# A change to a kernel

A Trainium2 kernel in Tile for eight cores. Each change is traced through the code before it is run; then its result is given, and at the end why.

## The reference

~~~python
import math
import jax
import jax.numpy as jnp
from jax import lax
import numpy as np
D_MODEL = 1024
BATCH = 1
SEQ = 1024
DEPTH = 1
D_INNER = 2 * D_MODEL
D_ATTN = D_INNER // 2
D_SSM = D_INNER - D_ATTN
SB_HEAD_DIM = 64
SB_HEADS = D_ATTN // SB_HEAD_DIM
SSM_HEAD_DIM = 64
SSM_HEADS = D_SSM // SSM_HEAD_DIM
SSM_GROUPS = 2
SSM_STATE = 128
CONV_WIDTH = 4
SSD_CHUNK = 128
Q_BLOCK = 128
NORM_EPS = 1e-6
D_XBC = D_SSM + 2 * SSM_GROUPS * SSM_STATE
D_PROJ = 4 * D_ATTN + D_XBC + SSM_HEADS + D_SSM
DT_MIN = 1e-3
DT_MAX = 1e-1
kernel_name = "hybrid_stickbreak_ssd_layer"
def rms_norm(x, gain):
    xf = x.astype(jnp.float32)
    y = xf * lax.rsqrt(jnp.mean(xf * xf, axis=-1, keepdims=True) + NORM_EPS)
    return (y * gain.astype(jnp.float32)).astype(x.dtype)
def stick_breaking_attention(q, k, v):
    seq = q.shape[1]
    scale = q.shape[-1] ** -0.5
    outs = []
    for blk in range(seq // Q_BLOCK):
        start = blk * Q_BLOCK
        end = start + Q_BLOCK
        z = jnp.einsum("bqhd,bkhd->bhqk", q[:, start:end], k[:, :end]).astype(jnp.float32) * scale
        t_idx = start + jnp.arange(Q_BLOCK)[:, None]
        s_idx = jnp.arange(end)[None, :]
        mask = s_idx < t_idx
        log_beta = jax.nn.log_sigmoid(z)
        log_one_minus = jnp.where(mask, jax.nn.log_sigmoid(-z), 0.0)
        tail = lax.cumsum(log_one_minus, axis=3, reverse=True) - log_one_minus
        weights = jnp.exp(jnp.where(mask, log_beta + tail, -jnp.inf))
        outs.append(jnp.einsum("bhqk,bkhd->bqhd", weights.astype(v.dtype), v[:, :end]))
    return jnp.concatenate(outs, axis=1)
def causal_depthwise_conv(u, w, b):
    ch = u.shape[-1]
    y = lax.conv_general_dilated(
        u, w[:, None, :].astype(u.dtype), window_strides=(1,),
        padding=[(CONV_WIDTH - 1, 0)], dimension_numbers=("NWC", "WIO", "NWC"),
        feature_group_count=ch)
    return y + b.astype(u.dtype)
def ssd_scan(xs, dt, a, b_in, c_in, d_skip):
    bsz, seq, nh, hp = xs.shape
    ng, ns = b_in.shape[-2:]
    hpg = nh // ng
    nc = seq // SSD_CHUNK
    cl = SSD_CHUNK
    xf = xs.astype(jnp.float32)
    xdt = (xf * dt[..., None]).reshape(bsz, nc, cl, ng, hpg, hp)
    bc = b_in.astype(jnp.float32).reshape(bsz, nc, cl, ng, ns)
    cc = c_in.astype(jnp.float32).reshape(bsz, nc, cl, ng, ns)
    log_decay = (dt * a).reshape(bsz, nc, cl, ng, hpg).transpose(0, 1, 3, 4, 2)
    a_cum = jnp.cumsum(log_decay, axis=-1)
    causal = jnp.tril(jnp.ones((cl, cl), dtype=bool))
    seg = a_cum[..., :, None] - a_cum[..., None, :]
    decay = jnp.exp(jnp.where(causal, seg, -jnp.inf))
    cb = jnp.einsum("bclgn,bcsgn->bcgls", cc, bc)
    y_diag = jnp.einsum("bcgrls,bcsgrp->bclgrp", cb[:, :, :, None] * decay, xdt)
    decay_to_end = jnp.exp(a_cum[..., -1:] - a_cum)
    chunk_states = jnp.einsum("bclgn,bcgrl,bclgrp->bcgrpn", bc, decay_to_end, xdt)
    chunk_decay = jnp.exp(a_cum[..., -1])
    def step(h, inp):
        st, dec = inp
        return h * dec[..., None, None] + st, h
    h0 = jnp.zeros((bsz, ng, hpg, hp, ns), jnp.float32)
    _, prev = lax.scan(step, h0, (jnp.moveaxis(chunk_states, 1, 0), jnp.moveaxis(chunk_decay, 1, 0)))
    prev = jnp.moveaxis(prev, 0, 1)
    y_off = jnp.einsum("bclgn,bcgrpn,bcgrl->bclgrp", cc, prev, jnp.exp(a_cum))
    y = (y_diag + y_off).reshape(bsz, seq, nh, hp)
    return y + xf * d_skip.astype(jnp.float32)[:, None]
def setup_float32(seed: int = 0) -> dict:
    key = jax.random.key(0)
    ks = jax.random.split(key, 16)
    f = jnp.float32
    nrm = jax.random.normal
    x = nrm(ks[0], (BATCH, SEQ, D_MODEL), f)
    c = nrm(ks[1], (BATCH, D_MODEL), f)
    w_ada = nrm(ks[2], (DEPTH, D_MODEL, 3 * D_MODEL), f) * D_MODEL ** -0.5
    b_ada = 0.02 * nrm(ks[3], (DEPTH, 3 * D_MODEL), f)
    norm_in_gain = 1.0 + 0.1 * nrm(ks[4], (DEPTH, D_MODEL), f)
    w_in = nrm(ks[5], (DEPTH, D_MODEL, D_PROJ), f) * D_MODEL ** -0.5
    conv_w = nrm(ks[6], (DEPTH, CONV_WIDTH, D_XBC), f) * CONV_WIDTH ** -0.5
    conv_b = 0.02 * nrm(ks[7], (DEPTH, D_XBC), f)
    dt0 = jnp.exp(jax.random.uniform(ks[8], (DEPTH, SSM_HEADS), f, math.log(DT_MIN), math.log(DT_MAX)))
    dt_bias = dt0 + jnp.log(-jnp.expm1(-dt0))
    a_log = jnp.log(jax.random.uniform(ks[9], (DEPTH, SSM_HEADS), f, 1.0, 16.0))
    d_skip = 1.0 + 0.1 * nrm(ks[10], (DEPTH, SSM_HEADS), f)
    sb_norm_gain = 1.0 + 0.1 * nrm(ks[11], (DEPTH, D_ATTN), f)
    ssm_norm_gain = 1.0 + 0.1 * nrm(ks[12], (DEPTH, D_SSM), f)
    w_out = nrm(ks[13], (DEPTH, D_INNER, D_MODEL), f) * D_INNER ** -0.5
    norm_f_gain = 1.0 + 0.1 * nrm(ks[14], (D_MODEL,), f)
    return {"x": x, "c": c, "w_ada": w_ada, "b_ada": b_ada, "norm_in_gain": norm_in_gain,
            "w_in": w_in, "conv_w": conv_w, "conv_b": conv_b, "dt_bias": dt_bias,
            "a_log": a_log, "d_skip": d_skip, "sb_norm_gain": sb_norm_gain,
            "ssm_norm_gain": ssm_norm_gain, "w_out": w_out, "norm_f_gain": norm_f_gain}
def reference_float32(x, c, w_ada, b_ada, norm_in_gain, w_in, conv_w, conv_b, dt_bias, a_log,
              d_skip, sb_norm_gain, ssm_norm_gain, w_out, norm_f_gain):
    bsz, seq, _ = x.shape
    splits = [D_ATTN, 2 * D_ATTN, 3 * D_ATTN, 4 * D_ATTN, 4 * D_ATTN + D_XBC,
              4 * D_ATTN + D_XBC + SSM_HEADS]
    c_act = jax.nn.silu(c)
    for layer in range(DEPTH):
        mod = c_act @ w_ada[layer] + b_ada[layer]
        shift, scale, gate = jnp.split(mod, 3, axis=-1)
        h = rms_norm(x, norm_in_gain[layer]) * (1.0 + scale[:, None, :]) + shift[:, None, :]
        proj = h @ w_in[layer]
        q, k, v, z_attn, xbc, dt_raw, z_ssm = jnp.split(proj, splits, axis=-1)
        o = stick_breaking_attention(
            q.reshape(bsz, seq, SB_HEADS, SB_HEAD_DIM),
            k.reshape(bsz, seq, SB_HEADS, SB_HEAD_DIM),
            v.reshape(bsz, seq, SB_HEADS, SB_HEAD_DIM)).reshape(bsz, seq, D_ATTN)
        y_attn = rms_norm(o, sb_norm_gain[layer]) * jax.nn.silu(z_attn)
        xbc = jax.nn.silu(causal_depthwise_conv(xbc, conv_w[layer], conv_b[layer]))
        xs, b_ssm, c_ssm = jnp.split(xbc, [D_SSM, D_SSM + SSM_GROUPS * SSM_STATE], axis=-1)
        dt = jax.nn.softplus((dt_raw + dt_bias[layer]).astype(jnp.float32))
        a = -jnp.exp(a_log[layer].astype(jnp.float32))
        y = ssd_scan(xs.reshape(bsz, seq, SSM_HEADS, SSM_HEAD_DIM), dt, a,
                     b_ssm.reshape(bsz, seq, SSM_GROUPS, SSM_STATE),
                     c_ssm.reshape(bsz, seq, SSM_GROUPS, SSM_STATE), d_skip[layer])
        y = y.reshape(bsz, seq, D_SSM).astype(x.dtype)
        y_ssm = rms_norm(y * jax.nn.silu(z_ssm), ssm_norm_gain[layer])
        mixed = jnp.concatenate([y_attn, y_ssm], axis=-1) @ w_out[layer]
        x = x + gate[:, None, :] * mixed
    return rms_norm(x, norm_f_gain)
_drawn_inputs = setup_float32
def setup_float32(seed=0):
    import zlib
    import numpy as np
    out = dict(_drawn_inputs(seed))
    spreads = {}
    factors = {'conv_b': 7.982, 'd_skip': 4.35}
    for name, (base, spread) in spreads.items():
        noise = np.random.default_rng([zlib.crc32(name.encode()), seed]).standard_normal(out[name].shape)
        drawn = base * np.exp(spread * noise) if base else spread * noise
        out[name] = jnp.asarray(drawn.astype(out[name].dtype))
    for name, factor in factors.items():
        out[name] = (out[name] * factor).astype(out[name].dtype)
    return out
def setup_inputs():
    return {k: jnp.asarray(v).astype(jnp.bfloat16) for k, v in setup_float32(0).items()}
def reference(**inputs):
    out = reference_float32(**{k: v.astype(jnp.float32) for k, v in inputs.items()})
    return jax.tree.map(lambda v: v.astype(jnp.bfloat16), out)
~~~

## The kernel

This version passes the check below. Parts that the changes do not touch are left out, as marked.

~~~python
from concourse import mybir, bass
BF = mybir.dt.bfloat16
F = mybir.dt.float32
ACT = mybir.ActivationFunctionType
OP = mybir.AluOpType
G = [list(range(8))]
NEG = -30000.0
EPS = 1e-6
PIECES = ((0, 512), (512, 256), (768, 256))
def input_shard_spec():
    ax = ("core_a", "core_b", "hbm")
    return {
        "w_ada": (None, None, ax),
        "b_ada": (None, ax),
        "dt_bias": (None, ax),
        "a_log": (None, ax),
        "d_skip": (None, ax),
        "sb_norm_gain": (None, ax),
        "ssm_norm_gain": (None, ax),
    }
def kernel(tc, ins, outs):
    nc = tc.nc
    out = outs[0]
    x, w_in = ins["x"], ins["w_in"]
    with tc.sbuf_pool(name="const", bufs=1) as cp, tc.sbuf_pool(name="work", bufs=2) as wp, \
            tc.psum_pool(name="zps", bufs=2) as zp, tc.psum_pool(name="mps", bufs=2) as mp, \
            tc.psum_pool(name="ops", bufs=1) as op_:
        def mm_bank(name="mm"):
            return mp.tile([128, 512], F, name=name, tag="mm")
        def T(shape, dt, name):
            return cp.tile(shape, dt, name=name)
        def load(eng, t, src):
            eng.dma_start(out=t, in_=src)
# ... lines 34 to 52 left out
        W = {}
        def loadw(name, off, width=128, tile_=None, lo=0):
            t = tile_ or T([128, 8, width], BF, "w" + name)
            load(nc.sync, t[:, :, lo:lo + width], w_r[:, :, bass.ds(off, width)])
            W[name] = t
# ... lines 58 to 66 left out
        def memv(t, v=0.0):
            nc.vector.memset(t, v)
# ... lines 69 to 85 left out
        def sel(name, in0, steps, shape=(128, 128), dtype=BF):
            t = T(list(shape), dtype, name)
            nc.gpsimd.memset(t[:], in0)
            for cmp, fill, base, cm, pat in steps:
                nc.gpsimd.affine_select(out=t[:], in_=t[:], compare_op=cmp, fill=fill, base=base,
                                        pattern=[[pat, shape[1]]], channel_multiplier=cm)
            return t
        ident = sel("ident", 0.0, [(OP.not_equal, 1.0, 0, 1, -1)])
        mhalf = T([128, 8], F, "mhalf")
# ... lines 95 to 99 left out
        def rest_consts():
            for h in range(2):
                for odd in range(2):
                    b = 64 * (1 - h) + 32 * odd
                    t = kaug[h][b:b + 32, :, :]
                    nc.gpsimd.affine_select(out=t, in_=t, compare_op=OP.is_gt, fill=0.0, base=odd,
                                            pattern=[[-1, 8], [0, 128]], channel_multiplier=2)
# ... lines 107 to 126 left out
        def square(t, on_act):
            junk = wp.tile([128, 1024], BF, name="junk", tag="junk")
            if on_act:
                nc.scalar.activation(out=junk[:], in_=xt[t][:], func=ACT.Square, accum_out=ssq[:, t:t + 1])
            else:
                nc.vector.scalar_tensor_tensor(out=junk[:], in0=xt[t][:], scalar=1.0, in1=xt[t][:], op0=OP.mult,
                                               op1=OP.mult, accum_out=ssq[:, t:t + 1])
        def scale(t):
            nc.vector.tensor_scalar(out=xt[t][:], in0=xt[t][:], scalar1=rstd[:, t:t + 1], scalar2=None, op0=OP.mult)
        def root(t):
            ms = wp.tile([128, 1], F, name="ms", tag="ms")
            nc.vector.tensor_scalar(out=ms[:], in0=ssq[:, t:t + 1], scalar1=1.0 / 1024, scalar2=EPS, op0=OP.mult, op1=OP.add)
            nc.gpsimd.tensor_tensor(out=rstd[:, t:t + 1], in0=ms[:], in1=mhalf[:, 0:1], op=OP.pow)
# ... lines 140 to 153 left out
        def transposes(half, mid=None):
            tp = [zp.tile([128, 4, 512], BF, name="tp", tag="z") for _ in range(2)]
            tps[half] = tp
            for t in range(4):
                for k in KORD:
                    nc.tensor.transpose(tp[k // 4][:, k % 4, t * 128:(t + 1) * 128], xt[half * 4 + t][:, k * 128:(k + 1) * 128], ident[:])
                if mid and t == 1:
                    mid()
        KORD = (0, 4, 1, 5, 2, 6, 3, 7)
        def modulate(half):
            for k in KORD:
                dst = hT[:, k, 4 + half * 512:4 + (half + 1) * 512]
                src = tps[half][k // 4][:, k % 4, :]
                if k < 4:
                    nc.vector.tensor_scalar(out=dst, in0=src, scalar1=gA[:, k:k + 1], scalar2=shift[:, k:k + 1],
                                            op0=OP.mult, op1=OP.add)
                else:
                    nc.scalar.activation(out=dst, in_=src, func=ACT.Identity, scale=gA[:, k:k + 1], bias=shift[:, k:k + 1])
        warm = op_.tile([128, 512], F, name="warm", tag="o")
# ... lines 173 to 175 left out
        def mod_proj():
            for j in range(3):
                for k in range(8):
                    nc.tensor.matmul(mps[:, j:j + 1], lhsT=wada[:, k, j * 128:(j + 1) * 128], rhs=cact[:, k:k + 1],
                                     start=(k == 0), stop=False)
                nc.tensor.matmul(mps[:, j:j + 1], lhsT=bada[0:1, j * 128:(j + 1) * 128], rhs=ones1[0:1, 0:1],
                                 start=False, stop=True)
            nc.tensor.transpose(ngp[:], vec1[:], ident[0:8, 0:8])
        ngp = mp.tile([128, 8], BF, name="ngp", tag="mm")
# ... lines 185 to 187 left out
        inc = cca.remote_dma_broadcast_einops(ag[:], mod[:], remote_sem=cca.sems[0], repeat="R p f -> S p R f")
        cca.wait_inc(cca.sems[0], inc, acquire=[ag[:]])
        for t in range(4, 8):
            load(nc.sync, xt[t][:], x[0, t * 128:(t + 1) * 128, :])
# ... lines 192 to 210 left out
        vps = mp.tile([128, 32], BF, name="vps", tag="mm")
# ... lines 212 to 221 left out
        def hs(k, half):
            return hT[:, k, 4 + half * 512:4 + (half + 1) * 512]
        def proj_cm(name, half, tag=None):
            ps = op_.tile([128, 512], F, name="pj", tag=tag) if tag else mm_bank()
            for i, k in enumerate(KORD):
                nc.tensor.matmul(ps[:], lhsT=W[name][:, k, :], rhs=hs(k, half), start=(i == 0), stop=(i == 7))
            return ps
        xsc = T([128, 1024], BF, "xsc")
        gz = {n: T([128, 1024], BF, "g" + n) for n in ("zs", "za")}
        def xs_half(half):
            ps = proj_cm("xs", half)
            nc.scalar.copy(out=raw[:, 4 + half * 512:516 + half * 512], in_=ps[:])
        def zs_half(half):
            ps = proj_cm("zs", half)
            nc.scalar.activation(out=gz["zs"][:, half * 512:(half + 1) * 512], in_=ps[:], func=ACT.Silu)
        def conv(dst, src, b, bias):
            n = dst.shape[-1]
            nc.vector.tensor_scalar(out=dst, in0=src[:, 1:1 + n], scalar1=vt[:, b:b + 1], scalar2=vt[:, bias:bias + 1],
                                    op0=OP.mult, op1=OP.add)
            for tap in range(1, 4):
                nc.vector.scalar_tensor_tensor(out=dst, in0=src[:, 1 + tap:1 + tap + n], scalar=vt[:, b + tap:b + tap + 1],
                                               in1=dst, op0=OP.mult, op1=OP.add)
        def conv_xs(half):
            conv(xsc[:, half * 512:(half + 1) * 512], raw[:, half * 512:half * 512 + 516], 0, 12)
        def silu_xs(half):
            sl = slice(half * 512, (half + 1) * 512)
            nc.scalar.activation(out=xsc[:, sl], in_=xsc[:, sl], func=ACT.Silu)
# ... lines 249 to 257 left out
        dtr = T([128, 8, 2], F, "dtr")
        def do_v(t0, n):
            ps = mm_bank()
            for i in range(n):
                t = t0 + i
                for k in range(8):
                    nc.tensor.matmul(ps[:, i * 130:i * 130 + 130], lhsT=hT[:, k, 4 + t * 128:4 + (t + 1) * 128], rhs=wv[:, k, :],
                                     start=(k == 0), stop=(k == 7))
            pv_ = ps[:, 0:n * 130].rearrange("p (t c) -> p t c", c=130)
            (nc.scalar.copy if t0 else nc.vector.tensor_copy)(out=vz[:, t0:t0 + n, :], in_=pv_[:, :, 0:128])
            (nc.scalar.copy if t0 else nc.vector.tensor_copy)(out=dtr[:, t0:t0 + n, :], in_=pv_[:, :, 128:130])
        do_v(0, 3)
        pv = nc.vector.partition_id()
# ... lines 271 to 280 left out
        for i, n in enumerate(("B", "C")):
            bp = mm_bank()
            for k in range(8):
                nc.tensor.matmul(bp[:, 0:260], lhsT=W[n][:, k, :], rhs=hbc[:, k, :], start=(k == 0), stop=(k == 7))
# ... lines 285 to 289 left out
        nc.scalar.activation(out=bcv[:], in_=bcv[:], func=ACT.Silu)
        inc = cca.remote_dma_broadcast_einops(bcr[:], bcv[:].rearrange("p a f -> p (a f)"), remote_sem=cca.sems[1],
                                              repeat="R p f -> S p R f")
        cca.wait_inc(cca.sems[1], inc, acquire=[bcr[:]])
        coll_a.__exit__(None, None, None)
        wout = T([128, 16, 1024], BF, "wout")
        wo_src = ins["w_out"][0, :, :].rearrange("(k p) n -> p k n", p=128)
        for i in range(4):
            nc.scalar.copy(out=wout[:, i * 4, 0:1], in_=bcv[:, 1, 0:1])
        for i in range(4):
            load(nc.sync, wout[:, i * 4:(i + 1) * 4, :], wo_src[:, i * 4:(i + 1) * 4, :])
        geo = {}
        for pc, (t0, n) in enumerate(PIECES):
            m = n // 8
            g = 128 // m
            geo[pc] = (t0, n, m, g, 1024 // g)
        xown, gfin, gate2 = {}, {}, {}
        def out_operands():
            for pc in range(3):
                t0, n, m, g, cw = geo[pc]
                xo = T([128, cw], BF, f"xown{pc}")
                xown[pc] = xo
                for gi in range(g):
                    load(nc.sync, xo[gi * m:(gi + 1) * m, :], x[0, bass.ds(ps_ * m + t0, m), gi * cw:(gi + 1) * cw])
                if m not in gfin:
                    gf = T([128, cw], BF, f"gfin{m}")
                    gfin[m] = gf
                    for gi in range(g):
                        load(nc.sync, gf[gi * m:(gi + 1) * m, :], ins["norm_f_gain"][gi * cw:(gi + 1) * cw].partition_broadcast(m))
        out_operands()
        def BC(i, cidx):
            return bcg[:, cidx // 2, i, (cidx % 2) * 128:(cidx % 2 + 1) * 128]
        gate = xt[1]
        pair = {}
        def make_gate():
            for hf in range(2):
                gps = op_.tile([128, 512], F, name="gps", tag="y" if hf else "o")
                for i in range(4):
                    k = hf * 4 + i
                    nc.tensor.matmul(gps[:, i * 128:(i + 1) * 128], lhsT=gbf[:, k:k + 1].to_broadcast([128, 128]), rhs=ident[:],
                                     start=True, stop=True)
                nc.scalar.copy(out=gate[:, hf * 512:(hf + 1) * 512], in_=gps[:])
        def fold_gate(lo, hi):
            for i in range(lo, hi):
                nc.gpsimd.tensor_tensor(out=wout[:, i, :], in0=wout[:, i, :], in1=gate[:], op=OP.mult)
        def make_pairs():
            for m in (64, 32):
                g = 128 // m
                e = T([128, m], F, f"pe{m}")
                nc.gpsimd.tensor_tensor(out=e[:], in0=ident[:, 0:m], in1=ident[:, m:2 * m], op=OP.add)
                for gi in range(2, g):
                    nc.gpsimd.tensor_tensor(out=e[:], in0=e[:], in1=ident[:, gi * m:(gi + 1) * m], op=OP.add)
                pr = T([128, g, m], F, f"pair{m}")
                nc.gpsimd.tensor_copy(out=pr[:], in_=e[:].unsqueeze(1).to_broadcast([128, g, m]))
                pair[m] = pr
        def make_gate2():
            for m in (64, 32):
                g = 128 // m
                cw = 1024 // g
                g2 = T([128, cw], BF, f"gate2_{m}")
                gate2[m] = g2
                for gi in range(g):
                    nc.gpsimd.tensor_copy(out=g2[gi * m:(gi + 1) * m, :], in_=gate[gi * m:(gi + 1) * m, gi * cw:(gi + 1) * cw])
        btok = T([128, 8, 128], BF, "btok")
        xdt = T([128, 8, 2, 64], BF, "xdt")
# ... lines 355 to 367 left out
        def prep_x():
            xps = mp.tile([128, 8, 128], BF, name="xps", tag="mm")
            for cidx in range(8):
                nc.tensor.transpose(xps[:, cidx, :], xsc[:, cidx * 128:(cidx + 1) * 128], ident[:])
            nc.vector.tensor_tensor(out=xdt[:].rearrange("p c h d -> p (c h) d"), in0=xps[:].rearrange("p c (h d) -> p (c h) d", h=2),
                                    in1=dt[:].rearrange("p c h -> p (c h)").unsqueeze(2).to_broadcast([128, 16, 64]), op=OP.mult)
        def take_b():
            nc.vector.tensor_copy(out=bcg[:].rearrange("p r a f -> p r (a f)"), in_=bcr[:, bass.ds(pvg * 4, 4), :])
        def prep_b():
            bps = mp.tile([128, 8, 128], BF, name="bps", tag="mm")
            for cidx in range(8):
                nc.tensor.transpose(bps[:, cidx, :], BC(0, cidx), ident[:])
            nc.vector.tensor_copy(out=btok[:], in_=bps[:])
        def prep_a():
            aps = mm_bank()
            for i, m in enumerate((triu, strict, allones)):
                for p in range(2):
                    nc.tensor.matmul(aps[:, i * 16:i * 16 + 16], lhsT=m[:], rhs=ldd[:, p, 0:16], start=(p == 0), stop=(p == 1))
            for p in range(2):
                nc.tensor.matmul(aps[0:48, 128:256], lhsT=ldd[:, p, :], rhs=triu[:], start=(p == 0), stop=(p == 1))
            nc.vector.tensor_copy(out=acs[:], in_=aps[:, 0:48])
            nc.vector.tensor_scalar(out=nacum[:], in0=aps[:, 0:16], scalar1=-1.0, scalar2=None, op0=OP.mult)
            nc.vector.tensor_copy(out=acT[0:32, :], in_=aps[0:32, 128:256])
            nc.vector.tensor_copy(out=hi32[32:48, :], in_=aps[32:48, 128:256])
            nc.vector.tensor_tensor(out=acT[32:48, :], in0=aps[32:48, 128:256], in1=hi32[32:48, :], op=OP.subtract)
        def prep_e():
            nc.scalar.activation(out=exps[:], in_=acs[:], func=ACT.Exp)
            nc.vector.tensor_tensor(out=xdte[:].rearrange("p c h d -> p (c h) d"), in0=xdt[:].rearrange("p c h d -> p (c h) d"),
                                    in1=exps[:, 16:32].unsqueeze(2).to_broadcast([128, 16, 64]), op=OP.mult)
        def do_q(half, tag=None):
            sl = slice(half * 512, (half + 1) * 512)
            ps = proj_cm("q", half, tag)
            for h in range(2):
                src, dst = ps[64 * h:64 * h + 64, :], qaug[h][64 * h:64 * h + 64, sl]
                if half == 0:
                    nc.scalar.mul(out=dst, in_=src, mul=0.125)
                else:
                    nc.vector.tensor_scalar(out=dst, in0=src, scalar1=0.125, scalar2=None, op0=OP.mult)
        def do_k(half, tag=None):
            ps = proj_cm("k", half, tag)
            for h in range(2):
                dst = kaug[h][64 * h:64 * h + 64, half * 4:half * 4 + 4, :].rearrange("p j s -> p (j s)")
                nc.vector.tensor_copy(out=dst, in_=ps[64 * h:64 * h + 64, :])
        def za_half(half, tag=None):
            ps = proj_cm("za", half, tag)
            (nc.scalar.copy if half else nc.vector.tensor_copy)(out=gz["za"][:, half * 512:(half + 1) * 512], in_=ps[:])
        def gate_za(half):
            sl = slice(half * 512, (half + 1) * 512)
            nc.scalar.activation(out=tza[:, sl], in_=gz["za"][:, sl], func=ACT.Tanh, scale=0.5)
            nc.vector.scalar_tensor_tensor(out=gz["za"][:, sl], in0=tza[:, sl], scalar=1.0, in1=gz["za"][:, sl], op0=OP.add, op1=OP.mult)
        def lo_of(t0, j):
            return max(0, j * 128 - t0)
        sp1 = T([128, 8, 2, 512], BF, "sp1")
        sp = [[xt[4 + j][:].rearrange("p (h t) -> p h t", h=2) for j in range(4)], [sp1[:, j, :, :] for j in range(8)]]
        def scores(t0, n, j, z, last):
            lo = lo_of(t0, j)
            diag = j * 128 >= t0
            for h in range(2):
                nc.tensor.matmul(z[:, h, lo:n], lhsT=kaug[h][:, j, :], rhs=qaug[h][:, t0 + lo:t0 + n],
                                 start=True, stop=(last and not diag))
                if diag:
                    nc.tensor.matmul(z[:, h, lo:lo + 128], lhsT=ident[:], rhs=negmask[:], start=False, stop=last)
        def pass1(qt, j):
            lo = lo_of(qt * 512, j)
            z = zp.tile([128, 2, 512], F, name="z", tag="z")
            t0 = qt * 512
            for h in range(2):
                r = slice(64 * h, 64 * h + 64)
                nc.tensor.matmul(z[:, h, lo:512], lhsT=kaug[h][r, j, :], rhs=qaug[h][r, t0 + lo:t0 + 512],
                                 start=True, stop=True, tile_position=(64 * h, 0))
            nc.scalar.activation(out=sp[qt][j][:, :, lo:512], in_=z[:, :, lo:512], func=ACT.Softplus)
            if j * 128 >= t0:
                d = sp[qt][j][:, :, lo:lo + 128]
                nc.gpsimd.affine_select(out=d, in_=d, compare_op=OP.is_gt, fill=0.0, base=0, pattern=[[0, 2], [1, 128]],
                                        channel_multiplier=-1)
        sbank = {}
        def sums(qt, j0):
            if j0 == 0:
                sbank[qt] = op_.tile([128, 512], F, name="s", tag="y" if qt else "o")
            s = sbank[qt]
            if qt == 0 and j0 == 0:
                for h in range(2):
                    b = 64 * (1 - h) + 32
                    nc.tensor.matmul(s[b:b + 32, :], lhsT=blk[:, 4, :], rhs=sp[qt][0][:, h, :], start=True, stop=False,
                                     tile_position=(0, b))
            for j in (j0, j0 + 1):
                if qt == 1 and j == 0:
                    continue
                late = qt == 1 and j >= 6
                lo = 256 if late else lo_of(qt * 512, j)
                for h in range(2):
                    b = 64 * (1 - h) + 32 * (j % 2)
                    nc.tensor.matmul(s[b:b + 32, lo:512], lhsT=blk[:, j // 2, :], rhs=sp[qt][j][:, h, lo:512],
                                     start=(late or j == (2 if qt else 0) or (j == 1 and qt == 1)),
                                     stop=(j >= (4 if qt else 2)), tile_position=(0, b))
        def sums_out(qt, lo=0, hi=512):
            s = sbank[qt]
            sl = slice(qt * 512 + lo, qt * 512 + hi)
            nc.vector.tensor_copy(out=qaug[0][64:128, sl], in_=s[64:128, lo:hi])
            nc.vector.tensor_copy(out=qaug[1][0:64, sl], in_=s[0:64, lo:hi])
        def sums_add():
            s = sbank[1]
            for h in range(2):
                r = slice(64 * (1 - h), 64 * (1 - h) + 64)
                nc.vector.tensor_tensor(out=qaug[h][r, 768:1024], in0=s[r, 256:512], in1=qaug[h][r, 768:1024], op=OP.add)
        hst = [T([128, 2, 64], F, f"hs{i}") for i in range(2)]
        Mt, ytoks, sqs = {}, {}, {}
        pays, recs, paya, reca = ([T([128, 8, geo[pc][2] + 2], BF, f"{n}{pc}") for pc in range(3)] for n in ("pays", "recs", "paya", "reca"))
        def ssd_a(p, inz=False):
            if inz:
                zt = zp.tile([128, 2, 512], F, name="zt", tag="z")
                abv = zt[:, 0, :].rearrange("p (a l) -> p a l", a=4)
                cbv = zt[:, 1, :].rearrange("p (a l) -> p a l", a=4)
            else:
                abv = mm_bank()[:].rearrange("p (a l) -> p a l", a=4)
                cbv = mm_bank()[:].rearrange("p (a l) -> p a l", a=4)
            nc.tensor.matmul(abv, lhsT=ident[:], rhs=negmask2[:].unsqueeze(1).to_broadcast([128, 4, 128]), start=True, stop=False)
            for a in range(4):
                col = 4 * p + a
                nc.tensor.matmul(abv[:, a, :], lhsT=selc[:, col:col + 1].to_broadcast([128, 128]), rhs=acT[:], start=False, stop=(a == 3))
            for i in range(2):
                cidx = 2 * p + i
                nc.tensor.matmul(cbv[:, i, :], lhsT=BC(0, cidx), rhs=BC(1, cidx), start=True, stop=True)
                nc.tensor.matmul(cbv[:, 2 + i, :], lhsT=btok[:, cidx, :], rhs=xdte[:, cidx, :, :].rearrange("p h d -> p (h d)"),
                                 start=True, stop=True)
            dec = wp.tile([128, 4, 128], BF, name="dec", tag="dec")
            for a in range(4):
                nc.scalar.activation(out=dec[:, a, :], in_=abv[:, a, :], func=ACT.Exp, bias=nacum[:, 4 * p + a:4 * p + a + 1])
            M = wp.tile([128, 4, 128], BF, name="M", tag="M", bufs=4)
            nc.vector.tensor_tensor(out=M[:].rearrange("p (c h) l -> p c h l", c=2), in0=dec[:].rearrange("p (c h) l -> p c h l", c=2),
                                    in1=cbv[:, 0:2, :].unsqueeze(2).to_broadcast([128, 2, 2, 128]), op=OP.mult)
            Mt[p] = M
            for i in range(2):
                cidx = 2 * p + i
                if cidx == 7:
                    continue
                nxt = hst[(cidx + 1) % 2]
                for h in range(2):
                    stp = cbv[:, 2 + i, h * 64:(h + 1) * 64]
                    if cidx == 0:
                        nc.vector.tensor_copy(out=nxt[:, h, :], in_=stp)
                    else:
                        nc.vector.scalar_tensor_tensor(out=nxt[:, h, :], in0=hst[cidx % 2][:, h, :],
                                                       scalar=exps[:, 32 + cidx * 2 + h:33 + cidx * 2 + h],
                                                       in1=stp, op0=OP.mult, op1=OP.add)
                nc.vector.tensor_copy(out=prev[:, cidx + 1, :], in_=nxt[:].rearrange("p h d -> p (h d)"))
        def ssd_b(p, tag):
            yps = op_.tile([128, 2, 2, 128], F, name="yps", tag=tag)
# ... lines 516 to 520 left out
            ytmp = wp.tile([128, 4, 64], F, name="ytmp", tag="ytmp")
            ytok = wp.tile([128, 256], BF, name="ytok", tag="ytok")
            nc.vector.tensor_tensor(out=ytmp[:], in0=yps[:, 1, :, :].rearrange("p c (h d) -> p (c h) d", h=2),
                                    in1=ea[:, 4 * p:4 * p + 4].unsqueeze(2).to_broadcast([128, 4, 64]), op=OP.mult)
            nc.vector.tensor_tensor(out=ytok[:], in0=yps[:, 0, :, :].rearrange("p c d -> p (c d)"),
                                    in1=ytmp[:].rearrange("p a d -> p (a d)"), op=OP.add)
            ytoks[p] = ytok
        def ssd_c(p):
            ytp = mp.tile([128, 256], BF, name="ytp", tag="mm")
            for i in range(2):
                nc.tensor.transpose(ytp[:, i * 128:(i + 1) * 128], ytoks[p][:, i * 128:(i + 1) * 128], ident[:])
            sl = slice(p * 256, (p + 1) * 256)
            ysk = wp.tile([128, 256], BF, name="ysk", tag="ysk")
            nc.vector.scalar_tensor_tensor(out=ysk[:], in0=xsc[:, sl], scalar=dsk[:, 0:1], in1=ytp[:], op0=OP.mult, op1=OP.add)
            yz = gz["zs"]
            nc.vector.tensor_tensor(out=yz[:, sl], in0=ysk[:], in1=yz[:, sl], op=OP.mult)
            pc = max(0, p - 1)
            m = geo[pc][2]
            r0, nr = (p * 4, 4) if p < 2 else (0, 8)
            nc.vector.tensor_scalar(out=pays[pc][:, r0:r0 + nr, 0:m], in0=yz[:, sl].rearrange("p (r f) -> p r f", r=nr),
                                    scalar1=vt2[:, 1:2], scalar2=None, op0=OP.mult)
        def ssd_sq(pc):
            t0, n = PIECES[pc]
            sq = wp.tile([128, 512], BF, name="sq", tag="sqs", bufs=3)
            nc.gpsimd.tensor_tensor(out=sq[:, 0:n], in0=gz["zs"][:, t0:t0 + n], in1=gz["zs"][:, t0:t0 + n], op=OP.mult)
            sqs[pc] = sq
        def stats(pc, sq, pay):
            t0, n, m, g, cw = geo[pc]
            stp = mm_bank()
            for i in range(8):
                for d in range(g):
                    nc.tensor.matmul(stp[d * m:(d + 1) * m, i:i + 1], lhsT=sq[:, i * m:(i + 1) * m], rhs=ones1[:], start=True, stop=True,
                                     tile_position=(0, d * m))
            nc.vector.tensor_copy(out=pay[:, :, m], in_=stp[:, 0:8])
            nc.vector.tensor_tensor(out=pay[:, :, m + 1], in0=stp[:, 0:8], in1=pay[:, :, m], op=OP.subtract)
        box = {}
        def open_b():
            box["c"] = tc.collective(replica_groups=G, shared_outs=[t[:] for t in recs + reca] + list(gats.values()), sems=10)
            box["cc"] = box["c"].__enter__()
            box["free"] = list(box["cc"].sems)
        def a2a(rec, pay):
            r = box["free"].pop()
            inc = box["cc"].remote_dma_broadcast_einops(rec[:], pay[:], remote_sem=r, rearrange="R p S f -> S p R f")
            box["cc"].wait_inc(r, inc, acquire=[rec[:]])
        def ssd_send(pc):
            stats(pc, sqs[pc], pays[pc])
            a2a(recs[pc], pays[pc])
        gats = {0: bcr[:], 1: hbc[:, :, 0:256], 2: T([128, 8, 256], BF, "gat2")[:]}
        def attend(pc, work):
            t0, n, m, g, cw = geo[pc]
            qt, off = t0 // 512, t0 % 512
            ops = op_.tile([128, 512], F, name="ops", tag="y" if pc % 2 else "o")
            top = (t0 + n) // 128 - 1
            pend = None
            def av(pend):
                j, w, lo = pend
                for h in range(2):
                    nc.tensor.matmul(ops[h * 64:h * 64 + 64, lo:n], lhsT=vz[:, j, h * 64:h * 64 + 64], rhs=w[:, h, lo:n],
                                     start=(j == 0), stop=(j == top), tile_position=(0, h * 64))
            for j in range(0, top + 1):
                lo = lo_of(t0, j)
                z = zp.tile([128, 2, 512], F, name="z", tag="z")
                scores(t0, n, j, z, False)
                for h in range(2):
                    nc.tensor.matmul(z[:, h, lo:n], lhsT=negtri[:], rhs=sp[qt][j][:, h, off + lo:off + n], start=False, stop=True)
                w = wp.tile([128, 2, 512], BF, name="w", tag="w")
                nc.scalar.activation(out=w[:, :, lo:n], in_=z[:, :, lo:n], func=ACT.Exp)
                for f in work.get(j, ()):
                    f()
                if pend:
                    av(pend)
                pend = (j, w, lo)
            av(pend)
            sqa = wp.tile([128, 512], BF, name="sqa", tag="sqa")
            nc.scalar.activation(out=sqa[:, 0:n], in_=ops[:, 0:n], func=ACT.Square)
            nc.vector.scalar_tensor_tensor(out=paya[pc][:, :, 0:m], in0=ops[:, 0:n].rearrange("p (r f) -> p r f", r=8),
                                           scalar=gah[:, 0:1], in1=gz["za"][:, t0:t0 + n].rearrange("p (r f) -> p r f", r=8),
                                           op0=OP.mult, op1=OP.mult)
            sqs['a', pc] = sqa
        def attn_send(pc):
            stats(pc, sqs['a', pc], paya[pc])
            a2a(reca[pc], paya[pc])
        tot = T([128, 6], F, "tot")
        rs = T([128, 6], F, "rs")
        acc = [T([128, geo[pc][4]], F, f"acc{pc}") for pc in range(3)]
        fin = T([128, 3], F, "fin")
        fsum = T([128, 3], F, "fsum")
        rf = T([128, 3], F, "rf")
        ob = [T([128, geo[pc][4]], BF, f"ob{pc}") for pc in range(3)]
        def half_proj(pc, rec, kb, col):
            t0, n, m, g, cw = geo[pc]
            c1 = slice(col, col + 1)
            nc.vector.tensor_reduce(out=tot[:, c1], in_=rec[:, :, m:m + 2], axis=mybir.AxisListType.XY, op=OP.add)
            nc.vector.tensor_scalar(out=tot[:, c1], in0=tot[:, c1], scalar1=1.0 / 1024, scalar2=EPS, op0=OP.mult, op1=OP.add)
            nc.gpsimd.tensor_tensor(out=rs[:, c1], in0=tot[:, c1], in1=mhalf[:, 0:1], op=OP.pow)
            ps = mm_bank()
            for k in range(8):
                for gi in range(g):
                    nc.tensor.matmul(ps[gi * m:(gi + 1) * m, 0:cw], lhsT=rec[:, k, 0:m], rhs=wout[:, kb + k, gi * cw:(gi + 1) * cw],
                                     start=(k == 0), stop=(k == 7), tile_position=(0, gi * m))
            return ps, rs[:, c1], m, cw
        def square_rows(pc):
            cw = geo[pc][4]
            junk2 = wp.tile([128, 512], BF, name="junk2", tag="sq")
            nc.scalar.activation(out=junk2[:, 0:cw], in_=acc[pc][:], func=ACT.Square, accum_out=fin[:, pc:pc + 1])
        def ssm_proj(pc, last=False):
            ps, r, m, cw = half_proj(pc, recs[pc], 8, pc)
            if last:
                t = wp.tile([128, 512], F, name="gt", tag="gt", bufs=1)
                nc.vector.scalar_tensor_tensor(out=t[:, 0:cw], in0=ps[:, 0:cw], scalar=r, in1=gate2[m][:], op0=OP.mult, op1=OP.mult)
                nc.vector.tensor_tensor(out=acc[pc][:], in0=acc[pc][:], in1=t[:, 0:cw], op=OP.add)
            else:
                nc.vector.scalar_tensor_tensor(out=acc[pc][:], in0=ps[:, 0:cw], scalar=r, in1=gate2[m][:], op0=OP.mult, op1=OP.mult)
                nc.vector.tensor_tensor(out=acc[pc][:], in0=acc[pc][:], in1=xown[pc][:], op=OP.add)
        def attn_proj(pc, last=True):
            ps, r, m, cw = half_proj(pc, reca[pc], 0, 3 + pc)
            nc.vector.scalar_tensor_tensor(out=acc[pc][:], in0=ps[:, 0:cw], scalar=r, in1=(acc if last else xown)[pc][:],
                                           op0=OP.mult, op1=OP.add)
            if pc == 2:
                square_rows(pc)
        def finish_a(pc):
            m = geo[pc][2]
            c1 = slice(pc, pc + 1)
            fp = mm_bank()
            nc.tensor.matmul(fp[:, 0:1], lhsT=pair[m][:].rearrange("p g m -> p (g m)"), rhs=fin[:, c1], start=True, stop=True)
            if pc == 2:
                nc.scalar.activation(out=rf[:, c1], in_=fp[:, 0:1], func=ACT.Abs_reciprocal_sqrt, scale=1.0 / 1024, bias=epst[:, 0:1])
                return
            nc.vector.tensor_scalar(out=fsum[:, c1], in0=fp[:, 0:1], scalar1=1.0 / 1024, scalar2=EPS, op0=OP.mult, op1=OP.add)
            nc.gpsimd.tensor_tensor(out=rf[:, c1], in0=fsum[:, c1], in1=mhalf[:, 0:1], op=OP.pow)
        def finish_b(pc):
            t0, n, m, g, cw = geo[pc]
            nc.vector.scalar_tensor_tensor(out=ob[pc][:], in0=acc[pc][:], scalar=rf[:, pc:pc + 1], in1=gfin[m][:], op0=OP.mult, op1=OP.mult)
            gat = gats[pc]
            parts = (slice(0, 64), slice(64, 128)) if pc == 2 else (slice(0, 128),)
            for q in parts:
                r = box["free"].pop()
                inc = box["cc"].remote_dma_broadcast_einops(gat[q, :, :], ob[pc][q, :], remote_sem=r, repeat="R p f -> S p R f")
                box["cc"].wait_inc(r, inc, acquire=[gat[q, :, :]])
            for gi in range(g):
                dst = out[0, t0:t0 + n, gi * cw:(gi + 1) * cw].rearrange("(r i) c -> i r c", i=m)
                nc.sync.dma_start(out=dst, in_=gat[gi * m:(gi + 1) * m, :, :])
        def fillers(count):
            warm = zp.tile([128, 2, 512], F, name="warm", tag="z")
            for _ in range(count):
                nc.tensor.matmul(warm[:, 0, :], lhsT=wz[:, 0:128], rhs=wz[:], start=True, stop=True)
        L = lambda f, *a: (lambda: f(*a))
        do_v(6, 2)
        make_gate()
        silu_xs(1)
        nc.scalar.activation(out=aexp[:], in_=hv[:, 1, :], func=ACT.Exp)
        make_pairs()
        make_gate2()
        nc.vector.tensor_tensor(out=dtb[:], in0=dtr[:], in1=hv[:, 0:1, :].to_broadcast([128, 8, 2]), op=OP.add)
        do_k(0)
        do_q(0)
# ... lines 677 to 681 left out
        nc.vector.scalar_tensor_tensor(out=ld[:], in0=dt[:], scalar=-1.0,
                                       in1=aexp[:].unsqueeze(1).to_broadcast([128, 8, 2]), op0=OP.mult, op1=OP.mult)
        for b in (0, 32):
            nc.vector.tensor_copy(out=ldd[:, 0, b:b + 16], in_=ldf)
        for b in (0, 32):
            nc.vector.tensor_tensor(out=ldd[:, 1, b:b + 16], in0=ldf, in1=ldd[:, 0, 0:16], op=OP.subtract)
        pass1(0, 0)
        pass1(0, 1)
# ... lines 690 to 696 left out
        vps2 = mp.tile([128, 2], BF, name="vps2", tag="mm")
        nc.tensor.transpose(vps2[:], vec2[:], ident[0:2, 0:2])
        nc.vector.tensor_copy(out=vt2[:], in_=vps2[:])
        nc.vector.tensor_scalar(out=gah[:], in0=vt2[:, 0:1], scalar1=0.5, scalar2=None, op0=OP.mult)
        sums(0, 2)
        sums_out(0)
        za_half(0, "y")
        prep_e()
        open_b()
        nc.gpsimd.memset(sp1[:, 7, :, 256:384], 0.0)
        fold_gate(0, 8)
        attend(0, {0: [L(ssd_a, 0)], 1: [L(gate_za, 0)], 2: [L(ssd_a, 1)]})
        ssd_a(2)
        ssd_a(3, True)
        pass1(1, 0)
        do_k(1, "y")
        pass1(1, 1)
        ssd_b(0, "o")
        za_half(1)
        pass1(1, 2)
        attn_send(0)
        ssd_c(0)
        pass1(1, 3)
        sums(1, 0)
        ssd_b(1, "o")
        pass1(1, 4)
        sums(1, 2)
        pass1(1, 5)
        sums(1, 4)
        sums_out(1, 0, 256)
        pass1(1, 6)
        sums_out(1, 256, 512)
        ssd_c(1)
        ssd_b(2, "o")
        pass1(1, 7)
        ssd_sq(0)
        attend(1, {0: [L(attn_proj, 0, False), L(sums, 1, 6), L(sums_add)], 1: [L(ssd_c, 2), L(ssd_b, 3, "o"), L(ssd_send, 0), L(ssd_sq, 1)],
                   2: [L(gate_za, 1)], 3: [L(ssd_c, 3), L(ssd_sq, 2)], 4: [L(ssd_send, 1), L(ssm_proj, 0, True)], 5: [L(ssd_send, 2)]})
        attend(2, {0: [L(square_rows, 0), L(ssm_proj, 1)], 1: [L(attn_send, 1), L(finish_a, 0)], 2: [L(finish_b, 0)], 3: [L(ssm_proj, 2)],
                   4: [L(attn_proj, 1)], 6: [L(square_rows, 1)], 7: [L(finish_a, 1)]})
        fillers(3)
        attn_send(2)
        fillers(5)
        nc.scalar.activation(out=rf[:, 2:3], in_=epst[:], func=ACT.Abs_reciprocal_sqrt, scale=1.0)
        finish_b(1)
        attn_proj(2)
        finish_a(2)
        finish_b(2)
        box["c"].__exit__(None, None, None)
        region.__exit__(None, None, None)
~~~

## The check

Each version is built for the chip and then run in the instruction-level simulator with its race detector on. The run must end, and the outputs must be finite and agree with the reference within bounds. A version can fail by a data race, a semaphore race, a deadlock, NaN or inf, wrong values, a read of memory that it has not written, or a refusal by the build. The simulator fills memory that was never written with NaN and refuses most reads of bytes that still belong to an earlier tile. Tile gives a tile its slot at its first write; tiles of one tag take their slots in the order in which the code first writes them, while other ready work may be reordered; a deadlock over slots is found when the kernel is built.

## Change 1, to the kernel above

~~~diff
--- before.py
+++ after.py
@@ -551,8 +551,7 @@
                 for d in range(g):
                     nc.tensor.matmul(stp[d * m:(d + 1) * m, i:i + 1], lhsT=sq[:, i * m:(i + 1) * m], rhs=ones1[:], start=True, stop=True,
                                      tile_position=(0, d * m))
-            nc.vector.tensor_copy(out=pay[:, :, m], in_=stp[:, 0:8])
-            nc.vector.tensor_tensor(out=pay[:, :, m + 1], in0=stp[:, 0:8], in1=pay[:, :, m], op=OP.subtract)
+            nc.vector.tensor_copy(out=pay[:].bitcast(F)[:, :, m // 2], in_=stp[:, 0:8])
         box = {}
         def open_b():
             box["c"] = tc.collective(replica_groups=G, shared_outs=[t[:] for t in recs + reca] + list(gats.values()), sems=10)
@@ -566,7 +565,7 @@
             stats(pc, sqs[pc], pays[pc])
             a2a(recs[pc], pays[pc])
         gats = {0: bcr[:], 1: hbc[:, :, 0:256], 2: T([128, 8, 256], BF, "gat2")[:]}
-        def attend(pc, work):
+        def attend(pc, work, first=()):
             t0, n, m, g, cw = geo[pc]
             qt, off = t0 // 512, t0 % 512
             ops = op_.tile([128, 512], F, name="ops", tag="y" if pc % 2 else "o")
@@ -583,6 +582,9 @@
                 scores(t0, n, j, z, False)
                 for h in range(2):
                     nc.tensor.matmul(z[:, h, lo:n], lhsT=negtri[:], rhs=sp[qt][j][:, h, off + lo:off + n], start=False, stop=True)
+                if j == 0:
+                    for f in first:
+                        f()
                 w = wp.tile([128, 2, 512], BF, name="w", tag="w")
                 nc.scalar.activation(out=w[:, :, lo:n], in_=z[:, :, lo:n], func=ACT.Exp)
                 for f in work.get(j, ()):
@@ -603,21 +605,34 @@
         tot = T([128, 6], F, "tot")
         rs = T([128, 6], F, "rs")
         acc = [T([128, geo[pc][4]], F, f"acc{pc}") for pc in range(3)]
+        accg = T([128, geo[2][4]], F, "accg")
         fin = T([128, 3], F, "fin")
         fsum = T([128, 3], F, "fsum")
         rf = T([128, 3], F, "rf")
         ob = [T([128, geo[pc][4]], BF, f"ob{pc}") for pc in range(3)]
+        halves = {}
+        def proj_mm(pc, rec, kb, ps, k0, k1):
+            t0, n, m, g, cw = geo[pc]
+            for k in range(k0, k1):
+                for gi in range(g):
+                    nc.tensor.matmul(ps[gi * m:(gi + 1) * m, 0:cw], lhsT=rec[:, k, 0:m], rhs=wout[:, kb + k, gi * cw:(gi + 1) * cw],
+                                     start=(k == 0), stop=(k == 7), tile_position=(0, gi * m))
+        def attn_half(pc):
+            halves['a', pc] = mm_bank()
+            proj_mm(pc, reca[pc], 0, halves['a', pc], 0, 4)
         def half_proj(pc, rec, kb, col):
             t0, n, m, g, cw = geo[pc]
             c1 = slice(col, col + 1)
-            nc.vector.tensor_reduce(out=tot[:, c1], in_=rec[:, :, m:m + 2], axis=mybir.AxisListType.XY, op=OP.add)
+            nc.vector.tensor_reduce(out=tot[:, c1], in_=rec[:].bitcast(F)[:, :, m // 2], axis=mybir.AxisListType.X, op=OP.add)
             nc.vector.tensor_scalar(out=tot[:, c1], in0=tot[:, c1], scalar1=1.0 / 1024, scalar2=EPS, op0=OP.mult, op1=OP.add)
             nc.gpsimd.tensor_tensor(out=rs[:, c1], in0=tot[:, c1], in1=mhalf[:, 0:1], op=OP.pow)
-            ps = mm_bank()
-            for k in range(8):
-                for gi in range(g):
-                    nc.tensor.matmul(ps[gi * m:(gi + 1) * m, 0:cw], lhsT=rec[:, k, 0:m], rhs=wout[:, kb + k, gi * cw:(gi + 1) * cw],
-                                     start=(k == 0), stop=(k == 7), tile_position=(0, gi * m))
+            key = ('a' if kb == 0 else 's', pc)
+            if key in halves:
+                ps = halves[key]
+                proj_mm(pc, rec, kb, ps, 4, 8)
+            else:
+                ps = mm_bank()
+                proj_mm(pc, rec, kb, ps, 0, 8)
             return ps, rs[:, c1], m, cw
         def square_rows(pc):
             cw = geo[pc][4]
@@ -638,6 +653,7 @@
                                            op0=OP.mult, op1=OP.add)
             if pc == 2:
                 square_rows(pc)
+                nc.vector.tensor_tensor(out=accg[:], in0=acc[pc][:], in1=gfin[m][:], op=OP.mult)
         def finish_a(pc):
             m = geo[pc][2]
             c1 = slice(pc, pc + 1)
@@ -650,9 +666,15 @@
             nc.gpsimd.tensor_tensor(out=rf[:, c1], in0=fsum[:, c1], in1=mhalf[:, 0:1], op=OP.pow)
         def finish_b(pc):
             t0, n, m, g, cw = geo[pc]
-            nc.vector.scalar_tensor_tensor(out=ob[pc][:], in0=acc[pc][:], scalar=rf[:, pc:pc + 1], in1=gfin[m][:], op0=OP.mult, op1=OP.mult)
             gat = gats[pc]
-            parts = (slice(0, 64), slice(64, 128)) if pc == 2 else (slice(0, 128),)
+            if pc == 2:
+                nc.scalar.mul(out=ob[2][0:64, :], in_=accg[0:64, :], mul=rf[0:64, 2:3])
+                nc.vector.tensor_scalar(out=ob[2][64:128, :], in0=accg[64:128, :], scalar1=rf[64:128, 2:3], scalar2=None, op0=OP.mult)
+                parts = (slice(0, 64), slice(64, 128))
+            else:
+                nc.vector.scalar_tensor_tensor(out=ob[pc][:], in0=acc[pc][:], scalar=rf[:, pc:pc + 1], in1=gfin[m][:],
+                                               op0=OP.mult, op1=OP.mult)
+                parts = (slice(0, 128),)
             for q in parts:
                 r = box["free"].pop()
                 inc = box["cc"].remote_dma_broadcast_einops(gat[q, :, :], ob[pc][q, :], remote_sem=r, repeat="R p f -> S p R f")
@@ -722,6 +744,7 @@
         pass1(1, 4)
         sums(1, 2)
         pass1(1, 5)
+        attn_half(0)
         sums(1, 4)
         sums_out(1, 0, 256)
         pass1(1, 6)
@@ -732,13 +755,12 @@
         ssd_sq(0)
         attend(1, {0: [L(attn_proj, 0, False), L(sums, 1, 6), L(sums_add)], 1: [L(ssd_c, 2), L(ssd_b, 3, "o"), L(ssd_send, 0), L(ssd_sq, 1)],
                    2: [L(gate_za, 1)], 3: [L(ssd_c, 3), L(ssd_sq, 2)], 4: [L(ssd_send, 1), L(ssm_proj, 0, True)], 5: [L(ssd_send, 2)]})
-        attend(2, {0: [L(square_rows, 0), L(ssm_proj, 1)], 1: [L(attn_send, 1), L(finish_a, 0)], 2: [L(finish_b, 0)], 3: [L(ssm_proj, 2)],
-                   4: [L(attn_proj, 1)], 6: [L(square_rows, 1)], 7: [L(finish_a, 1)]})
-        fillers(3)
+        attend(2, {0: [L(ssm_proj, 1)], 1: [L(finish_a, 0), L(attn_send, 1), L(finish_b, 0)], 3: [L(attn_proj, 1)],
+                   4: [L(square_rows, 1)], 5: [L(ssm_proj, 2), L(finish_a, 1), L(finish_b, 1)]}, [L(square_rows, 0)])
+        fillers(1)
         attn_send(2)
         fillers(5)
         nc.scalar.activation(out=rf[:, 2:3], in_=epst[:], func=ACT.Abs_reciprocal_sqrt, scale=1.0)
-        finish_b(1)
         attn_proj(2)
         finish_a(2)
         finish_b(2)
~~~

### Trace

1. Hunks, in order.
 - `stats`: two bf16 writes (high and low part) become one fp32 write through `pay[:].bitcast(F)[:, :, m // 2]`.
 - `attend`: new argument `first`, run at j=0 between the z matmuls and the Exp.
 - New tile `accg` [128, 256] fp32, dict `halves`, `proj_mm`, `attn_half`. `half_proj` reads the statistic as fp32 and may continue a bank begun earlier (pool `mp`, tag "mm", 2 slots).
 - `attn_proj`: writes `accg` for pc 2.
 - `finish_b`: for pc 2 the scaling is split between ScalarE and VectorE by partition halves.
 - Main sequence: `attn_half(0)` after `pass1(1, 5)`. The work lists of `attend(2)` are rearranged, `finish_b(1)` moves into j=5, and `fillers(3)` becomes `fillers(1)`.

2. Is the bitcast in range and aligned? `geo` gives m = 64, 32, 32, so `pays`/`paya` are [128, 8, 66], [128, 8, 34], [128, 8, 34] in bf16.
 As fp32 the last dimension is 33, 17, 17, and the index m // 2 is 32, 16, 16, the last word each time. Row pitches are 132 and 68 bytes, multiples of 4, and the word starts at byte 128 or 64. The payload write covers `0:m`, bytes 0 to 127 or 0 to 63. There is no overlap, and both former bf16 columns are covered, so the send of `pay[:]` finds every byte written.

3. Does the receiver read the same bytes? `rec` has the same shape, and the transfer is bf16 to bf16 with no cast, so the four bytes stay in order. `rec[:].bitcast(F)[:, :, m // 2]` is [128, 8], and reducing axis X gives [128, 1] into `tot[:, c1]`, in fp32. Formerly the sum over XY of high plus low gave nearly the same number.
 One half-word of an fp32 may look like a bf16 NaN in transit. No compute instruction reads those columns as bf16: `lhsT=rec[:, k, 0:m]` stops at m. A copy moves bits only. Whether some checker looks at values inside a copy is not shown by any line, so this stays a small remainder.

4. `attn_half(0)`: who writes its operands? `reca[0]` is received by `a2a` inside `attn_send(0)`, which stands after `pass1(1, 2)`, before `attn_half(0)`. Its `wait_inc(r, inc, acquire=[rec[:]])` covers the whole tile. `wout[:, 0..3, :]` was scaled by `fold_gate(0, 8)` before `attend(0)`, so the matmuls read folded weights, as k=4..7 do later.
 Can TensorE waiting there hang the eight cores? Each core's contribution to `reca[0]` depends on its own `attend(0)` and its stats, all earlier in program order than its `attn_half(0)`. No cycle forms across cores.

5. Is the split accumulation right? For pc 0, g=2 and cw=512. `proj_mm(..., 0, 4)` issues k=0 with `start` at output partitions 0..63 and 64..127, then k=1..3. `proj_mm(..., 4, 8)` issues k=4..7, with `stop` at k=7. The Trainium skill's PSUM page says first_mm clears bits over the bank on the quadrants written. The two gi starts cover disjoint quadrant pairs, so neither clears the other.
 The tile is one whole bank, so no other matmul's start touches it meanwhile. The interleaved matmuls in other banks do no harm. The key is `('a', 0)`, set by `attn_half` and looked up with kb == 0. `ssm_proj` uses kb=8, key 's', not in `halves`.

6. Can holding that bank deadlock the "mm" slots? Writes of the tag from there on:
 - `attn_half(0)` takes slot A.
 - `sums` uses `op_`, `pass1` uses `zp`, and `sums_out` is copies.
 - `ssd_c(1)`: `ytp` takes slot B. It depends on `ytoks[1]`, made by `ssd_b(1, "o")` earlier, and is freed by the `ysk` read.
 - `ssd_b(2, "o")` uses `op_` (partly left out, its printed tile is from `op_`).
 - `attend(1)` j=0: `attn_proj(0, False)` finishes the bank in A, and the VectorE operation reads it, freeing A.
 - j=1: `ssd_c(2)` takes the next free slot.
 Two live at most, and by its data A's release does not wait on any later "mm" tile: it needs `rs[:, 3:4]`, from VectorE and GpSimd on `reca[0]`. It closes at two slots.

7. The `first` hook. `square_rows(0)` reads `acc[0]`, completed in `attend(1)` j=4 by `ssm_proj(0, True)`. It writes `fin[:, 0:1]` and the SBUF tile `junk2`, and takes no PSUM slot, so the live z tile does not matter. `finish_a(0)` at j=1 reads `fin[:, 0:1]` afterwards.

8. `attend(2)` order by hand.
 - j=0: `ssm_proj(1)` needs `recs[1]`, sent in `attend(1)` j=4, and writes `acc[1]`.
 - j=1: `finish_a(0)`, `attn_send(1)` (using `sqs['a', 1]` from the end of `attend(1)`), `finish_b(0)`. The bank `fp`, then `stp`: each is drained by VectorE.
 - j=3: `attn_proj(1)` reads `reca[1]` and `acc[1]`, both written.
 - j=4: `square_rows(1)`.
 - j=5: `ssm_proj(2)` on `recs[2]`, writing `acc[2]`; then `finish_a(1)` with `fin[:, 1:2]`, and `finish_b(1)` with `rf[:, 1:2]`.
 - After: `attn_send(2)`, then `attn_proj(2)` adds to `acc[2]`, present since j=5.
 top is 7, so every key 0 to 5 is reached.

9. Semaphores. `sems=10`; pops are six in `a2a` and 1 + 1 + 2 in `finish_b`, ten in all, each semaphore used once. Moving `finish_b(1)` ahead of `attn_send(2)` changes which semaphore serves which transfer, but alike on all cores, so sender and waiter agree.
 Does `finish_b(1)` overwrite something still needed? `gats[1]` is `hbc[:, :, 0:256]`, whose readers are the B and C projections before the first collective closed, and `open_b` names it a shared output long before. That closes it. The output store waits for transfers which every core sends in the same order.

10. The tail of pc 2. `attn_proj` takes `m` from `half_proj`'s return, 32. `gfin[32]` is [128, 256] bf16, and `accg` and `acc[2]` are [128, 256] fp32: shapes agree and all are in SBUF at partition 0. `accg` is written before `finish_b(2)` reads it.
 `nc.scalar.mul(..., mul=rf[0:64, 2:3])` is a scale per partition, which the skill's ScalarE page lists as a [128,1] pointer operand. Does the builder's `mul` take such an operand? `do_q` only passes 0.125, so this remains a small doubt. The VectorE half has input, scalar and output all starting at partition 64, one quadrant.
 `rf[:, 2:3]` comes from `finish_a(2)` after the dummy activation on the same column, ordered by the tile's tracked accesses. The value acc·gfin·rf is the former product, reassociated in fp32.

11. `fillers(1)` writes one z tile that nothing reads, as before with three. Growth in SBUF is 1 KiB per partition for `accg`, small.

12. Weighing. No hunk shows a fault. The riskiest new access is the bank kept open from `attn_half(0)` to `attn_proj(0, False)`; it closes because only `ytp` of `ssd_c(1)` comes between, with two slots. Remainders are the per-partition operand of `nc.scalar.mul` and fp32 bits travelling in a bf16 tile. The forecast is a pass.

Verdict before the run: it passes the check (chance of passing: 84 in 100).

### Result

The version produced NaN or inf.

~~~text
concourse.bass_interp.WorkerFailure: Worker process crashed during simulation: 1 (exit code 1), 3 (exit code 1)
Worker 1 raised bass_rust.NonfiniteError: paya0_637 has 2 nan elements, 0.023674242424242424%
(The other workers' errors are in this exception's `raised`, and on stderr.)
~~~

## Trying a fix

Worker 1 reports 2 NaN elements in `paya0_637`; worker 3 also crashed, its text not shown. 0.023674% is 2 of 8448, that is 128 x 66: one destination's slice of `paya[0]` in bf16. Step 3 left this open. `stats` now stores an fp32 sum over bf16 columns m and m + 1, and `a2a` still sends `pay[:]` as bf16. The sum's low half is arbitrary mantissa bits; with bits 7 to 14 all ones and a nonzero remainder it reads as a bf16 NaN. The transfer has to read and write those words as fp32. Patching `a2a` covers every `pays` and `paya` send and keeps the single statistic write. `gats` carry true bf16.

~~~diff
--- before.py
+++ after.py
@@ -560,5 +560,6 @@
         def a2a(rec, pay):
             r = box["free"].pop()
-            inc = box["cc"].remote_dma_broadcast_einops(rec[:], pay[:], remote_sem=r, rearrange="R p S f -> S p R f")
+            inc = box["cc"].remote_dma_broadcast_einops(rec[:].bitcast(F), pay[:].bitcast(F), remote_sem=r,
+                                                        rearrange="R p S f -> S p R f")
             box["cc"].wait_inc(r, inc, acquire=[rec[:]])
         def ssd_send(pc):
~~~

Rows of 66 or 34 bf16 become 33 or 17 fp32 words over the same bytes. A payload pair takes its fp32 exponent from a finite bf16, so no pair is NaN or inf, and the statistic is a finite fp32. Byte counts, semaphores and `acquire` stay. The risk is whether the remote transfer accepts a bitcast view of a shared output declared as bf16, besides step 10's `nc.scalar.mul` operand; both look acceptable. Chance of passing: 82 in 100.

The patched version passed the check.

The pass confirms that the fp32 views build, that `shared_outs` declared as bf16 accept them, and that later parts, `nc.scalar.mul` included, hold together; no hunk was tested alone, and the patched version was not run on a chip. The same bytes move in the same order, so the patch only quiets the check. It gives up no overlap and no part of the change. `a2a` carries all six payloads, so no other printed place needs mending.

## Why change 1 failed

The deciding rule is that a bf16 element which is NaN stops the run even when it is only copied. No printed line states it; it follows from the message and from the pass once the same bytes were sent as fp32. About one 16-bit pattern in 256 is such a NaN.

Before the change the sum travelled as two real bf16 numbers, a high part and its remainder, so every column of the payload was finite as bf16.

On a chip only the checker objects: the Trainium skill's DMA page makes an ordinary copy a memcpy, and no printed compute instruction reads those columns as bf16.

The trace in hindsight. Step 3 went wrong. It named the mechanism, "One half-word of an fp32 may look like a bf16 NaN in transit", and then left it as a "small remainder" beside "A copy moves bits only". That is true of the machine, but the check given beforehand fails a version by "NaN or inf" and names no exception for copies. Step 12's "No hunk shows a fault", and its choice of the open bank as the riskiest new access, rest on that and are wrong too.

The likelihood was never counted. `paya0` holds 8 × 64 = 512 distinct sums per core; at about one low half in 256, if the low bits are spread evenly, about two per core would be NaN patterns. Over the three pieces and both payload kinds there are 2048 such sums per core. The printed `T([128, 8, geo[pc][2] + 2], BF, ...)` beside the fp32 write showed the mismatch.

Step 10's doubt about `nc.scalar.mul` with a per-partition operand was unfounded: the failing version was built with that line, and the patched version passed with it.

To carry over. Where fp32 words are packed into a bf16 tile by bitcast, check every later access made in the bf16 dtype, copies included, because this simulator rejects a low half-word that reads as NaN. Carrying the whole tile as fp32 is safe when the bf16 pairs in it are finite.
